# A change to a kernel

A Trainium2 kernel in raw Bass. Each change is traced through the code before it is run; then its result is given, and at the end why.

## The inputs

From the reference program:

~~~python
D_MODEL = 1024
BATCH = 1
SEQ = 256
DEPTH = 2
MLSTM_INNER = 2 * D_MODEL
MLSTM_HEADS = 4
MLSTM_HEAD_DIM = MLSTM_INNER // MLSTM_HEADS
MLSTM_CONV = 4
QKV_BLOCK = 4
MLSTM_CHUNK = 128
S5_GROUP = 16
S5_GROUPS = D_MODEL // S5_GROUP
S5_STATE = 64
S5_CHUNK = 128
DT_MIN = 0.001
DT_MAX = 0.1
D_FF = 2816
N_EXPERTS = 8
TOP_K = 2
N_EVEN = (DEPTH + 1) // 2
N_ODD = DEPTH // 2
DEEPNORM_ALPHA = (2 * DEPTH) ** 0.25
DEEPNORM_BETA = (8 * DEPTH) ** -0.25
LN_EPS = 1e-5
GRID_W = 64
CTX_LEN = 256
N_MIXERS = 3
EPS = 1e-6
ROPE_BASE = 10000.0
Q_BLOCK = 128
N_MOD = 6
MLA_HEADS = 8
MLA_NOPE = 128
MLA_ROPE = 64
MLA_V = 128
MLA_Q_RANK = 384
MLA_KV_RANK = 256
HG_HEADS = 8
HG_DK = D_MODEL // HG_HEADS
HG_DV = D_MODEL // HG_HEADS
HG_CHUNK = 64
DF_HEADS = 8
DF_DQK = D_MODEL // (2 * DF_HEADS)
DF_DV = 2 * DF_DQK
D_FF_2 = -(-(8 * D_MODEL) // (3 * 256)) * 256
N_MLA = (DEPTH + N_MIXERS - 1) // N_MIXERS
N_HG = (DEPTH + N_MIXERS - 2) // N_MIXERS
N_DF = DEPTH // N_MIXERS
def setup_inputs(seed=0):
    out = dict(first_inputs(seed))
    for name, value in second_inputs(seed + 1).items():
        if name != "x":
            out[name + "_2"] = value
    return out
def setup_inputs(seed=0):
    import zlib
    import numpy as np
    out = dict(_drawn_inputs(seed))
    spreads = {}
    factors = {'ada_b': 3.279,
     'ln_mix_g': 2.729,
     'ln_mix_b': 2.83,
     'ln_ffn_g': 2.924,
     'ln_ffn_b': 2.824,
     'mlstm_conv_b': 6.962,
     'mlstm_norm_w': 8.0,
     'mlstm_skip': 8.0,
     's5_lambda_re': 64.0,
     's5_lambda_im': 40.512,
     's5_b_re': 64.0,
     's5_b_im': 64.0,
     's5_c_re': 46.016,
     's5_c_im': 64.0,
     's5_log_dt': 55.424,
     's5_b_glu': 6.132,
     'norm1_w_2': 7.053,
     'norm2_w_2': 6.452,
     'mla_q_norm_w_2': 8.0,
     'mla_kv_norm_w_2': 8.0,
     'mla_qn_w_2': 8.0,
     'mla_qr_w_2': 8.0,
     'mla_kn_w_2': 8.0,
     'mla_kr_w_2': 8.0,
     'hg_o_norm_w_2': 27.082}
    for name, (base, spread) in spreads.items():
        noise = np.random.default_rng([zlib.crc32(name.encode()), seed]).standard_normal(out[name].shape)
        drawn = base * np.exp(spread * noise) if base else spread * noise
        out[name] = jnp.asarray(drawn.astype(out[name].dtype))
    for name, factor in factors.items():
        out[name] = (out[name] * factor).astype(out[name].dtype)
    return out
~~~

## The kernel

This version passes the check below. Parts that the changes do not touch are left out, as marked.

~~~python
from contextlib import ExitStack
import numpy as np
import concourse.bass as bass
from concourse import mybir
P = 128
F32 = mybir.dt.float32
ALU = mybir.AluOpType
ACT = mybir.ActivationFunctionType
AX = mybir.AxisListType
D = 1024
T = 256
DC = D // P
# ... lines 13 to 18 left out
DH = DI // NH
# ... lines 20 to 22 left out
FC = FF // P
FSTEPS = FC // 2
NE = 8
SLOTS = 96
QUADS = NE * FC // 4
SG, SP_, SH = 64, 64, 16
SL = T
NPAIR = SG // 2
AH = 8
NOPE, ROPE = 128, 64
QR, KVR = 384, 256
ATT_SCALE = (NOPE + ROPE) ** -0.5
RING = 6
SLOT = 2048
NB = 4
BANK = 512
LEVELS = [1, 2, 4, 8, 16, 32, 64]
ADA_STAGES = {"a": (0, 6), "b": (6, 18), "c": (24, 24)}
def shape_constants():
    p = np.arange(P)
    parts = {}
    def put(name, a):
        full = np.zeros((P, a.shape[1]), np.float32)
        full[: a.shape[0]] = a
        parts[name] = full
# ... lines 48 to 56 left out
    put("before", np.tile((np.arange(NE)[None] < np.arange(NE)[:, None]).reshape(1, -1), (P, 1)))
    rows = T // 64
    row = np.repeat(np.arange(rows, dtype=np.float32), 64)
    col = np.tile(np.arange(64, dtype=np.float32), rows)
    inv = np.power(np.float32(10000.0), -np.arange(0, 32, 2, dtype=np.float32) / np.float32(32)).astype(np.float32)
    ar, ac = row[:, None] * inv, col[:, None] * inv
    ang = np.concatenate([ar, ar, ac, ac], axis=-1).astype(np.float32)
    put("rope_cos", np.cos(ang).T)
    put("rope_sin", np.sin(ang).T)
    rot = np.zeros((ROPE, ROPE), np.float32)
# ... lines 67 to 71 left out
    put("rotT", rot.T)
    masks = [np.eye(P, dtype=bool)]
    for b in LEVELS:
        same = p[:, None] // (2 * b) == p[None] // (2 * b)
# ... lines 76 to 82 stand in the diff
        at += a.shape[1]
    return np.concatenate(list(parts.values()), 1).astype(np.float32), where
def reserve(counts):
    first, n = {}, 0
# ... lines 87 to 95 left out
def ended_by(q):
    return [e for e in range(NE) if (FC * (e + 1) - 1) // 4 == q]
# ... lines 98 to 143 left out
TILES = [("ada_a", 12), ("m_in", 16), ("ada_b", 36), ("m_out", 8), ("ffn0", 3 * FSTEPS), ("ada_c", 48), ("glu", 8),
         ("moe", 3 * FSTEPS * NE), ("mla_in", 3), ("mla_uq", 3), ("mla_ukv", 2), ("mla_o", 4),
         ("ffn2", 34), ("hg_z", 8), ("hg_q", 4), ("hg_i", 4), ("hg_g", 4), ("hg_o", 4),
         ("ffn3", 3 * FSTEPS)]
# ... lines 148 to 156 stand in the diff
        ("ffn3", 2 * FSTEPS), ("outT", 4)]
def build_program(nc, w, const, out):
    _, cols = shape_constants()
    tile_of, job_of = reserve(TILES), reserve(JOBS)
    with ExitStack() as ctx:
        signals = {}
        def S(name):
            if name not in signals:
                signals[name] = ctx.enter_context(nc.semaphore(name))
            return signals[name]
        def sb(name, shape, scope=ctx):
            return scope.enter_context(nc.sbuf_tensor(name, shape, F32))
        loaded = [S(f"slot_loaded{i}") for i in range(RING)]
        tile_begun = S("tile_begun")
        bank_full = [S(f"bank_full{i}") for i in range(NB)]
        bank_out = [S(f"bank_out{i}") for i in range(NB)]
        psum = ctx.enter_context(nc.psum_tensor("psum", [P, 8, BANK], F32))
        ring = sb("ring", [P, RING, SLOT])
# ... lines 175 to 177 left out
        xT = sb("xT", [P, DC, T])
        mod = sb("mod", [P, 4, 48, 2])
        mod1 = sb("mod1", [P, 4, 48, 2])
# ... lines 181 to 192 left out
        ident, ones = c_("ident"), c_("ones")
# ... lines 194 to 199 left out
        def wait_tile(pe, t, it=None, per=0):
            more = sum(n for m, n in more_loads.items() if m <= t and m % RING == t % RING)
            pe.wait_ge(loaded[t % RING], val(16 * (t // RING + 1 + more), it, 16 * (per // RING)))
        def wait_free(pe, j, it=None, per=0):
            if it is not None or j // NB > 0:
                pe.wait_ge(bank_out[j % NB], val(j // NB, it, per // NB))
        def wait_full(eng, j, it=None, per=0):
            eng.wait_ge(bank_full[j % NB], val(j // NB + 1, it, per // NB))
        def full(ins, j):
            ins.then_inc(bank_full[j % NB], 1)
        def out_of(ins, j):
            ins.then_inc(bank_out[j % NB], 1)
        def wait_out(eng, j, it=None, per=0):
            eng.wait_ge(bank_out[j % NB], val(j // NB + 1, it, per // NB))
        def bank(j):
            return psum[:, j % NB, :]
# ... lines 216 to 233 left out
        def step_of(it, j, g):
            return j if it is None else it * g + j
# ... lines 236 to 275 left out
        work = ExitStack()
# ... lines 277 to 284 left out
        earlier, slots = order_[:, 0], order_[:, 1]
# ... lines 286 to 300 left out
        res = xm.rearrange("p c t -> p (c t)")[:, 0:DC * T].rearrange("p (c t) -> p c t", t=T)
# ... lines 302 to 305 left out
        work = ExitStack()
# ... lines 307 to 323 left out
        def turn(k, p):
            return rot[:, :, k, bass.ds(p, 1), :].rearrange("p h o t -> p o h t").broadcast_to([P, 2, 2, SL // 2])
        def halves_of(a):
            return a.rearrange("p k (h t) -> p k h t", h=2)
        work = ExitStack()
        gate_bc = sb("gate_bc", [P, NE, T], work)
        gate8 = sb("gate8", [P, T], work)
        lg = sb("lg", [P, 8, 2, NE], work)
        cmp_ = sb("cmp_", [P, 2, 2, NE, NE], work)
        place = sb("place", [P, 2, NE], work)
        crowd = sb("crowd", [P, NE], work)
        gather = sb("gather", [P, 2, NE, SLOTS], work)
# ... lines 336 to 341 stand in the diff
        wgather = sqr.rearrange("p c t -> p (c t)")[:, 0:2 * NE * SLOTS].rearrange("p (a e s) -> p a e s", a=2, e=NE)
        zflat = zs.rearrange("p c t -> p (c t)")
        q_sil = zflat[:, 0:3 * P].rearrange("p (r f) -> p r f", r=3)
        q_hid = zflat[:, 3 * P:6 * P].rearrange("p (r f) -> p r f", r=3)
        q_hidT = zflat[:, 6 * P:12 * P].rearrange("p (b r s) -> p b r s", b=2, r=3)
        y_quarters = zflat[:, 8 * T:8 * T + 3 * T].rearrange("p (r n) -> p r n", r=3)
        all_hid = zflat[:, 0:8 * T].rearrange("p (b g t) -> p b g t", b=2, g=4)
        all_sil = zflat[:, 8 * T:12 * T].rearrange("p (g t) -> p g t", g=4)
        TURNED, SPREAD, DOWN = 3, NB, NB + 2
# ... lines 351 to 354 left out
        ctxT = sb("ctxT", [P, DC, T], second)
        norm_gain = sb("norm_gain", [P, DC, 2], second)
        halves = (xT, ctxT)
        work = ExitStack()
# ... lines 359 to 378 left out
        def item_of(m):
            kind, h, n = MLA_ITEMS[m]
            rows = ROPE if kind in ("qr", "kr") else P
            weight = {"cq": "mla_q_norm_w_2", "ckv": "mla_kv_norm_w_2", "kr": "mla_kr_w_2", "qn": "mla_qn_w_2",
                      "qr": "mla_qr_w_2", "kn": "mla_kn_w_2"}[kind]
            slots = {"cq": (0, 1, 2), "ckv": (0, 1), "kr": (2,)}.get(kind, (m % 3,))
            return kind, h, n, rows, mla_buf[kind], weight, slots
        work = ExitStack()
# ... lines 387 to 390 left out
        work = ExitStack()
# ... lines 392 to 407 left out
        def queries(h, a, b):
            at = h * T + a * P
            return span(ework2, at, [[2 * b, P // (2 * b)], [AH * T + b, 2], [1, b]])
        def att_blocks(g, cross):
            s, t = (1, 0) if cross else (0, 0)
            at = s * AH * T2 + 2 * g * T2 + T + t
# ... lines 414 to 425 left out
        def _(sp):
            def load(t, width, shape, src, it=None, per=0):
                if it is not None or t >= RING:
                    sp.wait_ge(tile_begun, val(t - RING + 2, it, per))
                dst = ring[:, t % RING, 0:width]
                for pattern, dims in shape:
                    dst = dst.rearrange(pattern, **dims)
                sp.dma_start(dst, src).then_inc(loaded[t % RING], 16)
            def load_cols(t, mat, n0, n, k0=0, kc=DC, it=None, per=0):
                src = mat[k0 * P:(k0 + kc) * P].rearrange("(c p) n -> p c n", p=P)[:, :, bass.ds(n0, n)]
                load(t, kc * n, [("p (c n) -> p c n", dict(c=kc))], src, it, per)
            def load_rows(t, mat, k0, it=None, per=0):
                src = mat[bass.ds(k0, 2 * P)].rearrange("(c p) n -> p c n", p=P)
# ... lines 439 to 445 stand in the diff
                    for j in range(6):
                        body(it, j)
            def ffn(t0, gate, up, down, steps=FSTEPS):
                def pair(t, s, it):
                    e = s // FSTEPS if steps > FSTEPS else 0
                    for i, mat in enumerate((gate, up)):
                        rows = mat[bass.ds(e * D, D)] if steps > FSTEPS else mat
                        load_cols(t + i, rows, (s % FSTEPS) * 256, 256, it=it, per=6)
                pair(t0, 0, None)
                def body(it, j):
                    s = step_of(it, j, 2)
                    t = t0 + 2 + 3 * j
                    pair(t, s + 1, it)
                    load_rows(t + 2, down, s * 256, it=it, per=6)
                repeat(sp, steps - 1, 2, body)
                load_rows(t0 + 3 * steps - 1, down, (steps - 1) * 256)
# ... lines 462 to 474 left out
            def stage_mlstm():
                t0 = tile_of["m_in"]
# ... lines 477 to 480 left out
                t0 = tile_of["m_out"]
# ... lines 482 to 486 left out
            def stage_s5():
# ... lines 488 to 491 left out
                t0, glu = tile_of["glu"], w["s5_w_glu"][0]
# ... lines 493 to 495 left out
            def stage_moe():
                w13, down = w["moe_w13"][0], w["moe_w2"][0]
                def gate_up_part(t, dst, q, i, g0, n):
                    e, c = chunk_at(q, g0)
                    src = w13[e, 2 * i * P:2 * (i + 1) * P].rearrange("(k p) (u n) -> p k u n", p=P, u=2)
                    for u in range(2):
                        sp.dma_start(dst[:, :, u, g0 * P:(g0 + n) * P], src[:, :, u, c * P:(c + n) * P]
                                     ).then_inc(loaded[t % RING], 16)
                for n, (kind, q, i) in enumerate(EXPERT_TILES):
# ... lines 505 to 509 left out
                    sp.wait_ge(tile_begun, t - RING + 2)
# ... lines 511 to 516 left out
            def stage_mla():
                sp.wait_ge(S("experts_done"), 1)
                sp.dma_start(ctx_tok, w["ctx_2"][0].rearrange("(a p) d -> p a d", p=P)).then_inc(S("ctx_in"), 16)
                mat, t = w["mla_w_in_2"][0], tile_of["mla_in"]
# ... lines 521 to 523 left out
                mat, t = w["mla_w_uq_2"][0], tile_of["mla_uq"]
                for i in range(3):
                    load_cols(t + i, mat, 576 * i, 576 if i < 2 else 384, kc=QR // P)
                mat, t = w["mla_w_ukv_2"][0], tile_of["mla_ukv"]
# ... lines 528 to 531 left out
            def stage_ffn2():
                t0 = tile_of["ffn2"]
# ... lines 534 to 538 left out
                for i in range(12):
                    k0 = 4 * (i % 6)
                    load_cols(t0 + 22 + i, w["ffn_w2_2"][0], 512 * (i // 6), 512, k0=k0, kc=min(4, FC - k0))
            def stage_hg():
                mat = w["hg_w_in_2"][0]
# ... lines 544 to 574 left out
        def _(pe):
            def mm_pair(t, j, src, kc=DC, start=True, stop_=True, it=None, per_t=0, per_j=0, width=256, before=None):
# ... lines 577 to 579 left out
                for n in range(2):
                    for k in range(kc):
                        if before is not None and n == 0:
                            before(k)
                        last = pe.matmul(bank(j)[:, n * T:(n + 1) * T],
                                         tile[:, k * width + n * P:k * width + (n + 1) * P], src(k),
                                         start=start and k == 0, stop=stop_ and k == kc - 1)
                        if n == 0 and k == 0:
                            last.then_inc(tile_begun, 1)
                full(last, j)
            def stats(j, src, n, width=T, rows=P):
                wait_free(pe, j)
                for k in range(n):
                    last = pe.matmul(bank(j)[0:rows, 0:width], ones[0:rows, 0:rows], src(k), start=k == 0, stop=k == n - 1)
                full(last, j)
            def turn(j, srcs, rows=P):
                wait_free(pe, j)
                for i, src in enumerate(srcs):
                    n = src.shape[0]
                    m = src.free_size()
                    last = pe.transpose(bank(j)[0:m, i * P:i * P + n], src, ident[0:n, 0:n])
# ... lines 601 to 609 stand in the diff
            def ada_step(stage, s, who, n):
                if s == 0:
                    pe.wait_ge(S("csil_ready"), 1)
                    if stage != "b":
                        pe.matmul(psum[:, 6, :], zeros[:], cst[:, 0:BANK], start=True, stop=True)
# ... lines 615 to 627 stand in the diff
            def ada_end(stage, n):
                ada_columns(stage, ADA_STAGES[stage][1] - 1, n).then_inc(S("mods_full"), 1)
            def token_sums(j, src, blocks, ready, first=True):
                for c in range(DC):
                    ready(c)
                    for a in blocks:
                        last = pe.matmul(bank(j)[:, a:a + 1], src(c, a), ones[:, 0:1], start=first and c == 0 and a == blocks[0],
                                         stop=c == DC - 1, skip_group_check=True)
                return last
            def spread_inverse(j, n):
                wait_free(pe, j)
                for a in range(n):
                    last = pe.matmul(bank(j)[:, a * P:(a + 1) * P], inverse_std[:, a:a + 1].broadcast_to([P, P]), ident,
                                     start=True, stop=True)
                full(last, j)
# ... lines 643 to 663 left out
            def ffn(name, steps, ready):
                hid = ffn_bufs[name][0]
                t0, j0 = tile_of[name], job_of[name]
                mm_pair(t0, j0, lambda k: act_in[:, k], before=ready)
                mm_pair(t0 + 1, j0 + 1, lambda k: act_in[:, k])
                def down(t, i, it, last_step=False):
                    wait_tile(pe, t, it, 6)
                    wait_out(pe, j0 + 2 * i + 1, it, 4)
                    for n in range(DC):
                        for k in range(2):
                            last = pe.matmul(psum[:, NB + n // 2, (n % 2) * T:(n % 2 + 1) * T],
                                             ring[:, t % RING, k * D + n * P:k * D + (n + 1) * P],
                                             hid[:, i % 2, k], start=False, stop=last_step and k == 1,
                                             skip_group_check=True)
# ... lines 678 to 712 left out
            def stage_mlstm():
# ... lines 714 to 719 left out
                for c in range(IC):
# ... lines 721 to 726 left out
                    if c % 4 == 3:
# ... lines 728 to 733 left out
                        if c == IC - 1:
                            last.then_inc(S("gates_full"), 1)
# ... lines 736 to 777 left out
                for h in range(NH):
# ... lines 779 to 791 left out
                    for g in range(2):
                        wait_free(pe, j + 2 + g)
                        for e in range(2):
                            for s in range(2):
                                at = h * DH + (2 * g + e) * P
# ... lines 797 to 827 left out
            def stage_s5():
# ... lines 829 to 863 left out
                for j in range(8):
                    mm_pair(tile_of["glu"] + j, job_of["glu"] + j, lambda k: gT[:, k])
                layer_norm(2, lambda g: pe.wait_ge(S("ln_sum_ready"), 4 + g + 1))
            def stage_moe():
                j = job_of["router"]
                wait_free(pe, j)
                for a in range(2):
                    for k in range(DC):
                        if a == 0:
                            pe.wait_ge(S("moe_in_ready"), k + 1)
                        last = pe.matmul(bank(j)[:, a * NE:(a + 1) * NE], act_in[:, k, a * P:(a + 1) * P], router_w[:, k],
                                         start=k == 0, stop=k == DC - 1)
                full(last, j)
# ... lines 877 to 886 stand in the diff
                for a, lhs in ((0, ones), (1, earlier)):
                    pe.matmul(bank(j)[:, NE:2 * NE], lhs, chosen[:, a], start=a == 0, stop=a == 1)
# ... lines 889 to 917 stand in the diff
                        for r in range(3):
                            for k in range(2):
                                for g in range(4):
                                    at = chunk_at(q, g)[0] * SLOTS + 32 * r
                                    last = pe.matmul(psum[32 * g:32 * g + 32, r, 0:2 * P].rearrange("p (u n) -> p u n", u=2),
                                                     xe[:, 2 * i + k, at:at + 32], tile[:, k, :, g * P:(g + 1) * P],
                                                     start=i == 0 and k == 0, stop=i == 3 and k == 1, skip_group_check=True)
# ... lines 925 to 928 left out
                    def turn_hidden(q):
                        for r in range(3):
                            pe.wait_ge(S("moe_hidden"), 3 * q + r + 1)
                            last = pe.transpose(psum[:, TURNED, r * P:(r + 1) * P], q_hid[:, r], ident)
                        last.then_inc(S("moe_turned"), 1)
                    def down(t, q, i):
                        wait_tile(pe, t)
# ... lines 936 to 943 stand in the diff
                                    last = pe.matmul(psum[32 * b:32 * b + 32, DOWN + r // 2, (r % 2) * T:(r % 2 + 1) * T],
                                                     q_hidT[:, q % 2, r, 32 * g:32 * g + 32], ring[:, t % RING, a:a + T],
                                                     start=c == 0 and r != 1, stop=c == FC - 1, skip_group_check=True)
                                    if (g % 2, r, b) == (0, 0, 0):
# ... lines 948 to 950 left out
                    def spread(e):
                        pe.wait_ge(S("moe_y_turned"), 16 * 12 * (e + 1))
                        for g in range(4):
                            pe.wait_ge(S("spread_out"), 4 * e + g + 1)
                            for n in range(2):
                                last = pe.matmul(psum[:, SPREAD + g % 2, n * T:(n + 1) * T],
                                                 ye[0:SLOTS, (2 * g + n) * P:(2 * g + n + 1) * P],
                                                 scatterT[0:SLOTS, e], start=True, stop=True)
                            last.then_inc(S("spread_full"), 1)
                    for n, (kind, q, i) in enumerate(EXPERT_TILES):
# ... lines 961 to 965 left out
                        else:
                            down(t, q, i)
                            if i == (0 if two_experts(q) else 1) and q + 1 < QUADS:
# ... lines 969 to 976 stand in the diff
                    for n, (kind, q, i) in enumerate(EXPERT_TILES):
                        t = tile_of["moe"] + n
                        wait_tile(pe, t)
                        if kind == "gate_up":
                            if i == 0 and q:
                                pe.wait_ge(S("all_hidden"), q)
                            tile = ring[:, t % RING].rearrange("p (k u n) -> p k u n", k=2, u=2)
                            for k in range(2):
                                for u in range(2):
                                    for g in range(4):
                                        last = pe.matmul(psum[:, g, u * T:(u + 1) * T], tile[:, k, u, g * P:(g + 1) * P],
                                                         act_in[:, 2 * i + k], start=i == 0 and k == 0 and u == 0,
                                                         stop=i == 3 and k == 1, skip_group_check=True)
# ... lines 990 to 993 left out
                        else:
                            pe.wait_ge(S("all_hidden"), q + 1)
                            for k in range(2):
                                for m in range(DC):
                                    last = pe.matmul(psum[:, NB + m // 2, (m % 2) * T:(m % 2 + 1) * T],
                                                     ring[:, t % RING, k * D + m * P:k * D + (m + 1) * P],
                                                     all_hid[:, q % 2, 2 * i + k], start=False, stop=False,
                                                     skip_group_check=True)
# ... lines 1002 to 1007 stand in the diff
                with pe.Else():
                    few_tokens()
                pe.wait_ge(S("ctx_in"), 16)
                for g in range(4):
                    turn(job_of["ctxT"] + g, [ctx_tok[:, a, (2 * g + d) * P:(2 * g + d + 1) * P]
                                              for d in range(2) for a in range(2)])
                layer_norm(3, lambda g: pe.wait_ge(S("ln_sum_ready"), 8 + g + 1))
            def mm_wide(j, t, col0, rows, src, kc, width, first, before=None):
                wait_free(pe, j)
                for k in range(kc):
                    if before is not None:
                        before(k)
                    at = k * width + col0
                    last = pe.matmul(bank(j)[0:rows], ring[:, t % RING, at:at + rows], src(k), start=k == 0, stop=k == kc - 1)
# ... lines 1022 to 1039 left out
            def stage_mla():
                rms2(0, rms_sq)
                for key in MLA_SEQ:
# ... lines 1043 to 1053 left out
                    name, h, n, rows, dst, weight, slots = item_of(m)
# ... lines 1055 to 1058 left out
                    if name in ("cq", "ckv", "kr"):
                        n0 = c + {"cq": 0, "ckv": 3, "kr": 5}[name]
# ... lines 1061 to 1116 left out
            def stage_ffn2():
                rms2(1, rms_sq2)
                t0, j0 = tile_of["ffn2"], job_of["ffn2"]
# ... lines 1120 to 1135 left out
                for i in range(12):
                    t, k0 = t0 + 22 + i, 4 * (i % 6)
# ... lines 1138 to 1142 left out
                    kc = min(4, FC - k0)
# ... lines 1144 to 1151 left out
            def stage_hg():
# ... lines 1153 to 1174 left out
                def gates(i):
# ... lines 1176 to 1223 left out
                for h in range(AH):
# ... lines 1225 to 1228 left out
                    for d in range(2):
                        last = pe.matmul(o, state[:, d, h, T:T + P], (qf, qb)[d][:, h], start=False, stop=d == 1,
                                         skip_group_check=True)
# ... lines 1232 to 1273 left out
        def _(act):
# ... lines 1275 to 1277 left out
            def layer_norm(i):
                for g in range(4):
                    act.wait_ge(S("ln_centred"), 4 * i + g + 1)
                    act.activation(sqr[:, 2 * g:2 * g + 2], res[:, 2 * g:2 * g + 2], ACT.Square).then_inc(S("ln_sq_ready"), 1)
                j = job_of[f"ln{i}"] + 1
                root(j, inverse_std[:, 0:2], bank(j)[:, 0:2], D, ln_eps)
            def mod_rows_out(stage, s):
                act.wait_ge(tile_begun, tile_of[f"ada_{stage}"] + 2 * s + 2)
                act.activation(mod_rows, psum[:, 6, :], ACT.Copy).then_inc(S("mod_rows_out"), 1)
# ... lines 1287 to 1387 left out
            def stage_s5():
# ... lines 1389 to 1393 left out
                for i in range(4):
                    j = job_of["glu"] + 2 * i + 1
                    wait_full(act, j)
                    if i >= 2:
                        wait_out(act, job_of["glu"] + 2 * (i - 2))
# ... lines 1399 to 1403 left out
            def stage_moe():
                act.wait_ge(S("logits_ready"), 1)
                act.activation(lg[:, 1], lg[:, 1], ACT.Exp).then_inc(S("exp_logits_ready"), 1)
                for g in range(4):
# ... lines 1408 to 1432 stand in the diff
                                act.dma_start(ye[32 * r:32 * r + 32, b * T:(b + 1) * T], y_quarters[32 * b:32 * b + 32, r]
                                              ).then_inc(S("moe_y_turned"), 16)
                    for q in range(QUADS):
                        for r in range(3):
# ... lines 1437 to 1441 left out
                        act.activation(q_hidT[:, q % 2].rearrange("p r s -> p (r s)"), psum[:, TURNED, 0:3 * P], ACT.Copy
                                       ).then_inc(S("moe_hidden_turned"), 1)
                    y_out(NE - 1)
                def all_tokens():
# ... lines 1446 to 1451 stand in the diff
                with act.Else():
                    few_tokens()
                for g in range(4):
                    j = job_of["ctxT"] + g
                    wait_full(act, j)
                    out_of(act.activation(ctxT[:, 2 * g:2 * g + 2], bank(j).rearrange("p (a t) -> p a t", a=2), ACT.Copy), j)
                layer_norm(3)
                act.activation(rms_sq[:, :, T:T2], ctxT[:], ACT.Square)
# ... lines 1460 to 1472 left out
            def stage_mla():
                rms2(0, rms_sq, lambda c: act.wait_ge(S("x2_ready"), c // 2 + 1), (0,))
                rms2_ctx(0, 2, 0)
                def item_root(m):
                    n, rows = item_of(m)[2:4]
# ... lines 1478 to 1482 left out
                for kind, m, c in MLA_SEQ:
# ... lines 1484 to 1487 left out
                    elif kind == "P":
                        name, h, n, rows, dst, weight, slots = item_of(m)
                        wait_full(act, j)
                        if slots[c] in last_use:
                            wait_full(act, mla_job["S", last_use[slots[c]], 0])
                        last_use[slots[c]] = m
                        at = c if n > 1 else h
# ... lines 1495 to 1538 left out
            def stage_hg():
# ... lines 1540 to 1559 left out
                def gates(i):
# ... lines 1561 to 1563 left out
                def keys(lev):
# ... lines 1565 to 1570 left out
                    act.activation(hi_half(ek, b), hi_half(kf[:, 1, :, 0:T], b), ACT.Copy).then_inc(S("ek_ready"), 1)
# ... lines 1572 to 1608 left out
        def _(dve):
# ... lines 1610 to 1728 left out
            def stage_mlstm():
# ... lines 1730 to 1738 left out
                dve.wait_ge(S("gates_full"), 1)
# ... lines 1740 to 1881 left out
            def stage_s5():
# ... lines 1883 to 1894 left out
                def pair(c, i):
# ... lines 1896 to 1898 left out
                    dve.wait_ge(bank_full[j % NB], c + (j // NB + 1))
# ... lines 1900 to 1948 left out
            def stage_moe():
                j = job_of["router"]
                wait_full(dve, j)
                logit, ex, m1, rank, tot, wt = (lg[:, i] for i in (0, 1, 2, 3, 4, 6))
                out_of(dve.tensor_copy(logit, bank(j)[:, 0:2 * NE].rearrange("p (a e) -> p a e", a=2)), j)
                dve.drain()
                dve.tensor_reduce(m1[:, :, 0:1], logit, AX.X, ALU.max)
                dve.drain()
                dve.tensor_tensor(ex, logit, m1[:, :, 0:1].broadcast_to([P, 2, NE]), ALU.subtract
                                  ).then_inc(S("logits_ready"), 1)
                lj = logit[:, :, None, :].broadcast_to([P, 2, NE, NE])
                le = logit[:, :, :, None].broadcast_to([P, 2, NE, NE])
                before = c_("before").rearrange("p (e j) -> p e j", e=NE)[:, None].broadcast_to([P, 2, NE, NE])
                dve.tensor_tensor(cmp_[:, 0], lj, le, ALU.is_gt)
                dve.tensor_tensor(cmp_[:, 1], lj, le, ALU.is_equal)
                dve.drain()
                dve.tensor_tensor(cmp_[:, 1], cmp_[:, 1], before, ALU.mult)
                dve.drain()
                dve.tensor_tensor(cmp_[:, 0], cmp_[:, 0], cmp_[:, 1], ALU.add)
# ... lines 1968 to 1974 stand in the diff
                dve.drain()
                dve.tensor_reduce(tot[:, :, 0:1], ex, AX.X, ALU.add)
                dve.drain()
                dve.reciprocal(tot[:, :, 0:1], tot[:, :, 0:1])
                dve.drain()
                dve.tensor_tensor(wt, ex, tot[:, :, 0:1].broadcast_to([P, 2, NE]), ALU.mult
                                  ).then_inc(S("top2_ready"), 1)
# ... lines 1982 to 2008 stand in the diff
                        dve.drain()
                        for g in range(4):
                            dve.wait_ge(S("spread_full"), 4 * e + g + 1)
                            dve.tensor_tensor(res[:, 2 * g:2 * g + 2], res[:, 2 * g:2 * g + 2],
                                              psum[:, SPREAD + g % 2].rearrange("p (a t) -> p a t", a=2), ALU.add
                                              ).then_inc(S("spread_out"), 1)
                    for q in range(QUADS):
                        for r in range(3):
                            dve.wait_ge(S("moe_silu"), 3 * q + r + 1)
                            dve.tensor_tensor(q_hid[:, r], q_sil[:, r], psum[:, r, P:2 * P], ALU.mult
# ... lines 2019 to 2032 stand in the diff
                            dve.tensor_tensor(all_sil[:, g], all_sil[:, g], gate_bc[:, chunk_at(q, g)[0]], ALU.mult)
                        dve.drain()
                        dve.tensor_tensor(all_hid[:, q % 2], all_sil, psum[:, 0:4, T:2 * T], ALU.mult
                                          ).then_inc(S("all_hidden"), 1)
# ... lines 2037 to 2039 left out
                is_crowded = dve.value_load(crowded[0:1, 0:1], min_val=0, max_val=1)
# ... lines 2041 to 2045 left out
            def rms2(i, m, norm, shift, dst):
                gain = col(norm, 0, DC)[:, :, None].broadcast_to([P, DC, 2])
                dve.tensor_tensor(norm_gain[:], mod1[:, m, shift + DC:shift + 2 * DC], gain, ALU.mult)
# ... lines 2049 to 2064 left out
            def stage_mla():
                rms2(0, 2, "norm1_w_20", 0, [a2[:, :, 0:T], a2[:, :, T:T2]])
                for kind, m, c in MLA_SEQ:
                    if kind != "S":
                        continue
                    name, h, n, rows, dst, weight, slots = item_of(m)
# ... lines 2071 to 2115 left out
            def stage_ffn2():
                rms2(1, 2, "norm2_w_20", 24, [a2[:, :, 0:T], a2[:, :, T:T2]])
                j0 = job_of["ffn2"]
                def body(it, i):
                    for n in range(2):
# ... lines 2121 to 2123 left out
                        at = val(2 * i + n, it, 6)
# ... lines 2125 to 2212 left out
            def stage_ffn3():
                rms2(3, 3, "norm2_w_21", 24, [act_in[:]])
                hidden_steps("ffn3", FSTEPS)
                for c in range(DC):
                    if c % 2 == 0:
                        dve.wait_ge(S("ffn3_sum"), c // 2 + 1)
                    dve.scalar_tensor_tensor(xT[:, c], psum[:, NB + c // 2, (c % 2) * T:(c % 2 + 1) * T],
                                             mod[:, 3, 40 + c, 0:1], xT[:, c], ALU.mult, ALU.add).then_inc(S("x_final"), 1)
# ... lines 2221 to 2231 left out
        def _(pool):
# ... lines 2233 to 2239 left out
            pool.wait_ge(S("gates_full"), 1)
# ... lines 2241 to 2304 left out
            for kind, m, c in MLA_SEQ:
                if kind == "S":
                    name, h, n, rows, dst, weight, slots = item_of(m)
# ... lines 2308 to 2355 left out
~~~

## The check

Each version is built for the chip and then run in the instruction-level simulator with its race detector on. The run must end, and the outputs must be finite and agree with the reference within bounds. A version can fail by a data race, a semaphore race, a deadlock, NaN or inf, wrong values, a read of memory that it has not written, or a refusal by the build. The simulator fills memory that was never written with NaN and refuses most reads of bytes that still belong to an earlier tile.

## Change 1, to the kernel above

~~~diff
--- before.py
+++ after.py
@@ -76,7 +76,7 @@
         masks.append(same & (p[:, None] // b != p[None] // b))
     put("levels", np.concatenate(masks, 1).astype(np.float32))
     put("earlier", (p[:, None] < p[None]).astype(np.float32))
-    put("slots", np.tile(p[None], (P, 1)))
+    put("slots", np.tile(p[None] + 1, (P, 1)))
     where, at = {}, 0
     for name, a in parts.items():
         where[name] = (at, at + a.shape[1])
@@ -148,9 +148,7 @@
 JOBS = [("params", 5), ("xT", 4), ("m_fold", 4), ("m_in", 16), ("m_qk", 16), ("m_fsel", 1),
         ("m_v", 8), ("m_cT", 1), ("m_rows", NH), ("m_head", 4 * NH),
         ("m_out", 4), ("ln0", 3), ("ffn0", 2 * FSTEPS), ("ln1", 3), ("s_bT", 4), ("s_cT", 4),
-        ("s_pair", NPAIR), ("glu", 8), ("ln2", 3), ("router", 1), ("u_tok", 4), ("gateT", 1),
-        ("places", 1), ("gates", 4), ("scatterT", 4), ("gather", 16),
-        ("ctxT", 4), ("ln3", 3), ("rms0", 2),
+        ("s_pair", NPAIR), ("glu", 8), ("ln2", 3), ("router", 1), ("u_tok", 4), ("places", 1), ("ctxT", 4), ("ln3", 3), ("rms0", 2),
         ("mla_seq", len(MLA_SEQ)), ("rope", AH + 1), ("attn", len(ATTN_SEQ)), ("mla_o", 8), ("rms1", 2),
         ("ffn2", 4 * FSTEPS), ("rms2", 2), ("hg_z", 16), ("hg_q", 4), ("hg_i", 8), ("hg_g0", 1),
         ("hg_g1", 1), ("hg_wk", 8), ("hg_g2", 1), ("hg_state", 4), ("hg_g3", 1), ("hg_sums", 1), ("hg_spread", 4), ("hg_o", 4), ("rms3", 2),
@@ -336,6 +334,7 @@
         scatterT = sb("scatterT", [P, NE, T], work)
         xe = sb("xe", [P, DC, NE * SLOTS], work)
         ye = sb("ye", [P, D], work)
+        last_scatter = sb("last_scatter", [P, 3, T], work)
         crowded = work.enter_context(nc.sbuf_tensor("crowded", [P, 1], mybir.dt.int32))
         work.close()
         u_tok = zs[:, 8:16].rearrange("p c t -> p (c t)").rearrange("p (a d) -> p a d", a=2)
@@ -439,7 +438,8 @@
                 load(t, 2 * D, [("p (c n) -> p c n", dict(c=2))], src, it, per)
             def ada(t0, mat, n0, tiles):
                 def body(it, j):
-                    load_cols(t0 + j, mat, step_of(it, j, 6) * 256 + n0, 256, it=it, per=6)
+                    s = step_of(it, j // 2, 3)
+                    load_cols(t0 + j, mat, s * BANK + n0, BANK, k0=4 * (j % 2), kc=4, it=it, per=6)
                 for j in range(6):
                     body(None, j)
                 with sp.Fori(1, tiles // 6) as it:
@@ -601,9 +601,8 @@
                 full(last, j)
             def ada_columns(stage, s, n):
                 pe.wait_ge(S("mod_rows_out"), ADA_STAGES[stage][0] + s + 1)
-                swapped = (tile_of[f"ada_{stage}"] + 2 * s) % RING == RING - 1
                 for m in range(4):
-                    at = (4 * s + (m + 2 * swapped) % 4) * n + (24 if stage == "b" else 0)
+                    at = (4 * s + m) * n + (24 if stage == "b" else 0)
                     last = pe.matmul(psum[:, 7, at:at + n], mod_rows[:, m * P:(m + 1) * P], c_("partial")[:, 0:n],
                                      start=True, stop=True)
                 return last
@@ -615,13 +614,12 @@
                 else:
                     ada_columns(stage, s - 1, n)
                 t = tile_of[f"ada_{stage}"] + 2 * s
-                wait_tile(pe, t)
-                wait_tile(pe, t + 1)
-                slots = ring[:, 0:RING:RING - 1] if t % RING == RING - 1 else ring[:, t % RING:t % RING + 2]
                 for k in range(DC):
+                    if k % 4 == 0:
+                        wait_tile(pe, t + k // 4)
                     g = 32 * (k % 4)
                     last = pe.matmul(psum[g:g + n, 6, :], csil[:, k, who:who + n],
-                                     slots[:, :, k * 256:(k + 1) * 256],
+                                     ring[:, (t + k // 4) % RING, (k % 4) * BANK:(k % 4 + 1) * BANK],
                                      start=k < 4, stop=k >= 4, skip_group_check=True)
                     if k in (0, DC - 1):
                         last.then_inc(tile_begun, 1)
@@ -877,10 +875,9 @@
                 for g in range(4):
                     a, c0 = g // 2, 4 * (g % 2)
                     turn(job_of["u_tok"] + g, [act_in[:, c0 + i, a * P:(a + 1) * P] for i in range(4)])
-                pe.wait_ge(S("top2_ready"), 1)
-                turn(job_of["gateT"], [lg[:, 6, 0], lg[:, 6, 1]])
                 j = job_of["places"]
                 pe.wait_ge(S("order_in"), 16)
+                pe.wait_ge(S("chosen_ready"), 1)
                 wait_free(pe, j)
                 chosen = lg[:, 3]
                 pe.matmul(bank(j)[:, 0:NE], earlier, chosen[:, 0], start=True, stop=True)
@@ -889,29 +886,29 @@
                 for a in range(2):
                     last = pe.matmul(bank(j)[:, 2 * NE:3 * NE], ones, chosen[:, a], start=a == 0, stop=a == 1)
                 full(last, j)
-                wait_out(pe, job_of["gateT"])
                 for g in range(4):
-                    j = job_of["gates"] + g
-                    wait_free(pe, j)
-                    for i in range(2):
-                        last = pe.matmul(bank(j)[:, i * T:(i + 1) * T],
-                                         ident[0:NE, 2 * g + i:2 * g + i + 1].broadcast_to([NE, P]), gate8[0:NE],
-                                         start=True, stop=True)
-                    full(last, j)
-                pe.wait_ge(S("slots_ready"), 1)
-                for g in range(4):
-                    turn(job_of["scatterT"] + g, [wgather[:, a, 2 * g + i] for i in range(2) for a in range(2)])
-                wait_out(pe, job_of["u_tok"] + 3)
-                for g in range(16):
-                    j, c, e4 = job_of["gather"] + g, g // 2, 4 * (g % 2)
-                    wait_free(pe, j)
-                    for a in range(2):
-                        last = pe.matmul(bank(j)[:, 0:4 * SLOTS], u_tok[:, a, c * P:(c + 1) * P],
-                                         gather[:, a, e4:e4 + 4].rearrange("p e s -> p (e s)"), start=a == 0, stop=a == 1)
-                    full(last, j)
-                wait_out(pe, job_of["gather"] + 15)
-                wait_out(pe, job_of["gather"] + 14)
+                    wait_out(pe, job_of["u_tok"] + g)
+                wait_out(pe, j)
+                def gather_tokens():
+                    pe.wait_ge(S("gather_ready"), 1)
+                    for g in range(16):
+                        c, e4 = g // 2, 4 * (g % 2)
+                        if g >= 4:
+                            pe.wait_ge(S("gathered_out"), g - 3)
+                        for a in range(2):
+                            last = pe.matmul(psum[:, g % 4, 0:4 * SLOTS], u_tok[:, a, c * P:(c + 1) * P],
+                                             gather[:, a, e4:e4 + 4].rearrange("p e s -> p (e s)"), start=a == 0, stop=a == 1)
+                        last.then_inc(S("gathered"), 1)
+                    pe.wait_ge(S("wgather_ready"), 1)
+                    for g in range(4):
+                        for i in range(2):
+                            for a in range(2):
+                                at = i * T + a * P
+                                last = pe.transpose(psum[0:SLOTS, NB + g, at:at + P], wgather[:, a, 2 * g + i], ident)
+                        last.then_inc(S("scatterT_full"), 1)
+                    pe.wait_ge(S("gathered_out"), 16)
                 def few_tokens():
+                    gather_tokens()
                     def gate_up(t, q, i):
                         wait_tile(pe, t)
                         tile = ring[:, t % RING].rearrange("p (k u n) -> p k u n", k=2, u=2)
@@ -936,8 +933,8 @@
                         pe.wait_ge(S("moe_hidden_turned"), q + 1)
                         for g in (2 * i, 2 * i + 1):
                             e, c = chunk_at(q, g)
-                            if c == 0 and e:
-                                pe.wait_ge(S("moe_y_out"), e)
+                            if c == 0:
+                                pe.wait_ge(*((S("moe_y_out"), e) if e else (S("scatterT_out"), 4)))
                             for r in range(3):
                                 for b in range(4):
                                     a = (g % 2) * D + b * T
@@ -969,8 +966,29 @@
                                 turn_hidden(q + 1)
                                 for e in ended_by(q - 1):
                                     spread(e)
-                    spread(NE - 1)
+                    pe.wait_ge(S("last_scatter_in"), 16 * 12)
+                    pe.wait_ge(S("moe_y_out"), NE)
+                    for r in range(3):
+                        for n in range(2):
+                            for b in range(4):
+                                rows = slice(32 * b, 32 * b + 32)
+                                last = pe.matmul(psum[:, b, n * T:(n + 1) * T], y_quarters[rows, r, n * P:(n + 1) * P],
+                                                 last_scatter[rows, r], start=r == 0 and n == 0, stop=r == 2,
+                                                 skip_group_check=True)
+                    last.then_inc(S("last_spread"), 1)
                 def all_tokens():
+                    pe.wait_ge(S("top2_ready"), 1)
+                    for a in range(2):
+                        last = pe.transpose(psum[0:NE, 0, a * P:(a + 1) * P], lg[:, 6, a], ident)
+                    last.then_inc(S("gateT_full"), 1)
+                    pe.wait_ge(S("gate8_ready"), 1)
+                    for g in range(4):
+                        for i in range(2):
+                            last = pe.matmul(psum[:, g, i * T:(i + 1) * T],
+                                             ident[0:NE, 2 * g + i:2 * g + i + 1].broadcast_to([NE, P]), gate8[0:NE],
+                                             start=True, stop=True)
+                        last.then_inc(S("gates_full"), 1)
+                    pe.wait_ge(S("gates_out"), 4)
                     for b in range(4):
                         pe.matmul(psum[:, NB + b, :], zeros[:], cst[:, 0:BANK],
                                   start=True, stop=False, skip_group_check=True)
@@ -1002,6 +1020,7 @@
                                     if k == 0 and m == 0:
                                         last.then_inc(tile_begun, 1)
                     last.then_inc(S("all_summed"), 1)
+                pe.wait_ge(S("crowded_ready"), 1)
                 is_crowded = pe.value_load(crowded[0:1, 0:1], min_val=0, max_val=1)
                 with pe.If(is_crowded != 0):
                     all_tokens()
@@ -1408,25 +1427,31 @@
                     j = job_of["u_tok"] + g
                     wait_full(act, j)
                     out_of(act.activation(u_tok[:, g // 2, (g % 2) * BANK:(g % 2 + 1) * BANK], bank(j), ACT.Copy), j)
-                act.wait_ge(S("slots_ready"), 1)
-                for g in range(4):
-                    j = job_of["scatterT"] + g
-                    wait_full(act, j)
-                    out_of(act.activation(scatterT[0:SLOTS, 2 * g:2 * g + 2],
-                                          bank(j)[0:SLOTS].rearrange("p (e t) -> p e t", e=2), ACT.Copy), j)
-                for g in range(16):
-                    j = job_of["gather"] + g
-                    wait_full(act, j)
-                    out_of(act.activation(xe[:, g // 2, (g % 2) * 4 * SLOTS:(g % 2 + 1) * 4 * SLOTS],
-                                          bank(j)[:, 0:4 * SLOTS], ACT.Copy), j)
                 def few_tokens():
+                    for g in range(16):
+                        act.wait_ge(S("gathered"), g + 1)
+                        act.activation(xe[:, g // 2, (g % 2) * 4 * SLOTS:(g % 2 + 1) * 4 * SLOTS],
+                                       psum[:, g % 4, 0:4 * SLOTS], ACT.Copy).then_inc(S("gathered_out"), 1)
+                    for g in range(4):
+                        act.wait_ge(S("scatterT_full"), g + 1)
+                        act.activation(scatterT[0:SLOTS, 2 * g:2 * g + 2],
+                                       psum[0:SLOTS, NB + g].rearrange("p (e t) -> p e t", e=2), ACT.Copy
+                                       ).then_inc(S("scatterT_out"), 1)
                     def y_out(e):
                         act.wait_ge(S("moe_y_full"), e + 1)
                         act.activation(y_quarters.rearrange("p r n -> p (r n)"),
                                        psum[:, DOWN:DOWN + 2].rearrange("p b n -> p (b n)")[:, 0:3 * T], ACT.Copy
                                        ).then_inc(S("moe_y_out"), 1)
+                        if e == NE - 1:
+                            return
                         if e:
                             act.wait_ge(S("spread_full"), 4 * e)
+                        else:
+                            act.wait_ge(S("scatterT_out"), 4)
+                            for r in range(3):
+                                for b in range(4):
+                                    act.dma_start(last_scatter[32 * b:32 * b + 32, r], scatterT[32 * r:32 * r + 32, NE - 1]
+                                                  ).then_inc(S("last_scatter_in"), 16)
                         act.wait_ge(S("moe_y_out"), e + 1)
                         for r in range(3):
                             for b in range(4):
@@ -1446,6 +1471,7 @@
                     for q in range(QUADS):
                         act.wait_ge(S("all_full"), q + 1)
                         act.activation(all_sil, psum[:, 0:4, 0:T], ACT.Silu).then_inc(S("all_silu"), 1)
+                act.wait_ge(S("crowded_ready"), 1)
                 is_crowded = act.value_load(crowded[0:1, 0:1], min_val=0, max_val=1)
                 with act.If(is_crowded != 0):
                     all_tokens()
@@ -1968,7 +1994,7 @@
                 dve.drain()
                 dve.tensor_reduce(rank[:, :, :, None], cmp_[:, 0], AX.X, ALU.add)
                 dve.drain()
-                dve.tensor_scalar(rank, rank, 1.5, None, ALU.is_lt)
+                dve.tensor_scalar(rank, rank, 1.5, None, ALU.is_lt).then_inc(S("chosen_ready"), 1)
                 dve.wait_ge(S("exp_logits_ready"), 1)
                 dve.drain()
                 dve.tensor_tensor(ex, ex, rank, ALU.mult)
@@ -1982,27 +2008,21 @@
                 j = job_of["places"]
                 dve.wait_ge(S("order_in"), 16)
                 wait_full(dve, j)
-                dve.tensor_copy(place[:], bank(j)[:, 0:2 * NE].rearrange("p (a e) -> p a e", a=2))
-                out_of(dve.tensor_reduce(crowd[:, 0:1], bank(j)[:, 2 * NE:3 * NE], AX.X, ALU.max), j)
-                dve.drain()
-                dve.tensor_scalar(crowded[:], crowd[:, 0:1], 0.5, None, ALU.is_gt)
-                for a in range(2):
-                    for e in range(NE):
-                        dve.tensor_scalar(gather[:, a, e], slots[:, 0:SLOTS], place[:, a, e:e + 1], rank[:, a, e:e + 1],
-                                          ALU.is_equal, ALU.mult)
-                        dve.tensor_scalar(wgather[:, a, e], slots[:, 0:SLOTS], place[:, a, e:e + 1], wt[:, a, e:e + 1],
-                                          ALU.is_equal, ALU.mult)
-                dve.drain().then_inc(S("slots_ready"), 1)
-                j = job_of["gateT"]
-                wait_full(dve, j)
-                out_of(dve.tensor_copy(gate8[0:NE], bank(j)[0:NE, 0:T]), j)
-                for g in range(4):
-                    j = job_of["gates"] + g
-                    wait_full(dve, j)
-                    out_of(dve.tensor_copy(gate_bc[:, 2 * g:2 * g + 2], bank(j).rearrange("p (e t) -> p e t", e=2)), j)
+                dve.tensor_reduce(crowd[:, 0:1], bank(j)[:, 2 * NE:3 * NE], AX.X, ALU.max)
+                out_of(dve.scalar_tensor_tensor(place[:], bank(j)[:, 0:2 * NE].rearrange("p (a e) -> p a e", a=2), 1.0, rank,
+                                                ALU.add, ALU.mult), j)
+                dve.drain()
+                dve.tensor_scalar(crowded[:], crowd[:, 0:1], SLOTS + 0.5, None, ALU.is_gt).then_inc(S("crowded_ready"), 1)
+                def per_choice(v):
+                    return v[:, :, :, None].broadcast_to([P, 2, NE, SLOTS])
+                slot_at = slots[:, None, None, 0:SLOTS].broadcast_to([P, 2, NE, SLOTS])
+                dve.tensor_tensor(gather[:], slot_at, per_choice(place[:]), ALU.is_equal).then_inc(S("gather_ready"), 1)
+                dve.drain()
+                dve.tensor_tensor(wgather, gather[:], per_choice(wt), ALU.mult).then_inc(S("wgather_ready"), 1)
                 dve.drain()
                 def few_tokens():
                     dve.memset(res[:], 0.0)
+                    dve.wait_ge(S("scatterT_out"), 4)
                     for i in range(2):
                         dve.drain().then_inc(S("spread_out"), 1)
                     def add(e):
@@ -2019,14 +2039,26 @@
                                               ).then_inc(S("moe_hidden"), 1)
                         for e in ended_by(q - 2):
                             add(e)
-                    add(NE - 1)
+                        if q == QUADS - 3:
+                            dve.drain()
+                            for c in range(DC):
+                                dve.scalar_tensor_tensor(res[:, c], res[:, c], mod1[:, 1, 40 + c, 0:1], xT[:, c],
+                                                         ALU.mult, ALU.add)
+                    dve.wait_ge(S("last_spread"), 1)
                     dve.drain().then_inc(S("experts_done"), 1)
                     for c in range(DC):
-                        last = dve.scalar_tensor_tensor(res[:, c], res[:, c], mod1[:, 1, 40 + c, 0:1], xT[:, c],
-                                                        ALU.mult, ALU.add)
+                        last = dve.scalar_tensor_tensor(res[:, c], psum[:, c // 2, (c % 2) * T:(c % 2 + 1) * T],
+                                                        mod1[:, 1, 40 + c, 0:1], res[:, c], ALU.mult, ALU.add)
                         if c % 2:
                             last.then_inc(S("ln_sum_ready"), 1)
                 def all_tokens():
+                    dve.wait_ge(S("gateT_full"), 1)
+                    dve.tensor_copy(gate8[0:NE], psum[0:NE, 0, 0:T]).then_inc(S("gate8_ready"), 1)
+                    for g in range(4):
+                        dve.wait_ge(S("gates_full"), g + 1)
+                        dve.tensor_copy(gate_bc[:, 2 * g:2 * g + 2], psum[:, g].rearrange("p (e t) -> p e t", e=2)
+                                        ).then_inc(S("gates_out"), 1)
+                    dve.drain()
                     for q in range(QUADS):
                         dve.wait_ge(S("all_silu"), q + 1)
                         for g in range(4):
~~~

### Trace

1. Hunks in order.
 - Constants: "slots" becomes 1..128 in every row.
 - JOBS: gateT, gates, scatterT and gather are removed (1 + 4 + 4 + 16 = 25 jobs), so later numbers move.
 - SBUF: `last_scatter` [P, 3, T] is added, 3 KiB per partition.
 - SP `ada`: a tile holds four k-chunks by 512 columns.
 - PE `ada_columns` and `ada_step`: no swap; the slot is taken per k half.
 - PE router: waits on `chosen_ready`; gateT and gates leave the common path.
 - PE `gather_tokens`: banks 0-3 and 4-7; `gather_ready`, `gathered`, `gathered_out`, `wgather_ready`, `scatterT_full`.
 - PE `down`: first wait on `scatterT_out`. PE tail: last expert spread into banks 0-3 with `last_spread`. PE `all_tokens`: gateT and gates on raw banks; `gates_full`, `gates_out`.
 - `crowded_ready` on PE and ACT; ACT evacuations and last-scatter DMAs.
 - DVE: `chosen_ready`, places, threshold `SLOTS + 0.5`, whole-tensor one-hots, early residual, final sum out of PSUM, gate copies in `all_tokens`.

2. Ada tiles. For j = 0, 1 the loader takes s = 0 with k0 = 0 and 4; for j = 5, s = 2 and k0 = 4; at it = 1, j = 0, s = 3. Width is 4 * 512 = 2048 = SLOT. PE reads slot `(t + k // 4) % RING` at `(k % 4) * BANK`, which matches. Can a slot be overwritten early? Load t+6 waits for `tile_begun` t+2, which is the k = 7 matmul, after every read of tiles t and t+1. Load t+5 waits for t+1, which is k = 0 and follows all of step s-1. Both halves have their own `wait_tile`. The output columns are now in order, so dropping `swapped` is right. Closed.

3. One-hots. place becomes (count + 1) * chosen, so 0 for an unchosen pair and 1.. for a chosen one; slots run 1..96, so 0 never matches. `scalar_tensor_tensor` has one PSUM input and one SBUF input, which is allowed. `dve.drain()` stands between place and gather, and between gather and wgather. wt was written before, with `wait_full` and drains between. Closed.

4. Which branch? Column sums in `2 * NE:3 * NE` are tokens per expert. The old threshold 0.5 always chose `all_tokens`; the new 96.5 chooses `few_tokens` when no expert has over 96 of 512 assignments (mean 64). The data are not on the page, so both branches need tracing.

5. Entry to raw banks. Assuming plain numbering, u_tok is four consecutive jobs and covers all of banks 0-3, and places follows. PE does `wait_out` on all five, so banks 0-3 are empty at the branch. `crowded_ready` orders the int32 flag for PE and ACT. DVE drains before its own load. Closed.

6. `gather_tokens`. Group g = 4 reuses bank 0 after `gathered_out` 1; g = 15 reuses bank 3 after 12. The u_tok writers are covered by the `wait_out` calls. Banks 4-7 receive scatterT; SPREAD = 4, 5 waits on `spread_out`, which DVE gives only after `scatterT_out` 4, and DOWN = 6, 7 waits on `scatterT_out` 4 when e = 0 and c = 0. Gate-up into banks 0-2 follows `gathered_out` 16. Closed.

7. Early residual. The ends are q = 38 for e = 6 and q = 43 for e = 7. DVE adds e = 6 at q = 40; at q = 41 = QUADS - 3 it drains and folds in xT. No further add touches res. Closed.

8. Last spread operands. y_quarters rows 32b hold channels b*T.., and last_scatter repeats rows 32r of scatterT for each b. Row tiles b write different banks b, so the row-tile rule of the Trainium skill's page on PSUM is kept. start at r = 0, n = 0 clears the bank's bits; n = 1 then overwrites its own columns. `last_scatter_in` 16 * 12 is the sum of 12 DMAs and is waited in full. The earlier readers of banks 0-3 are behind `moe_y_out` NE. Closed on the write side.

9. Who frees banks 0-3 after the last spread? DVE executes:
 `dve.wait_ge(S("last_spread"), 1)`
 `dve.drain().then_inc(S("experts_done"), 1)`
 then for c = 0..7 reads `psum[:, c // 2, ...]`, which is banks 0, 0, 1, 1, 2, 2, 3, 3. So `experts_done` rises before these reads. SP waits on `experts_done` 1 and starts the ctx_tok DMA, which gives `ctx_in` 16. PE leaves the branch, waits on `ctx_in` 16, and runs `turn(job_of["ctxT"] + g, ...)` for g = 0..3.

10. Does `wait_free` in `turn` hold PE? It needs bank_out of j // NB, the outs of all earlier jobs in that bank. The raw spread is not a job and increments no bank_out. By plain numbering u_tok is 159..162, places 163 and ctxT 164..167: bank 0 needs 41, met by job 160, and the last, bank 3, needs 41, met by 163. PE has already waited for those outs. Any four consecutive ctxT jobs cover banks 0-3 whatever the offset. `ln_sum_ready` is waited on only later, in `layer_norm(3, ...)`. So nothing orders DVE's reads of banks 0-3 before PE's transposes into them.

11. Could the DMA's duration hide it? That is time, not order. No semaphore runs from the DVE reads to the PE writes. In the earlier `few_tokens` the loop after `experts_done` read only SBUF (res, mod1, xT), so its placement was harmless there; the change put PSUM behind it. The skill's PSUM page says two engines in one bank and quadrant collide without arbitration and must be guarded by semaphore. The suspicion stands.

12. The other branch, `all_tokens`. The name `gates_full` already exists: in stage_mlstm PE does `last.then_inc(S("gates_full"), 1)` at c = IC - 1, and DVE waits for 1 there. `S` returns the same semaphore, so it stands at 1 on entry. DVE's wait for g + 1 = 1 passes at once, and bank 0 is read before or during PE's gate matmuls; g = 1 passes after the first group, and so on, one group too early each time. This too is an unordered PSUM access between PE and DVE.

13. Remaining places. `gate8_ready` orders gate8, and the PE matmul into bank 0 waits behind it. `last_scatter` has a writer for all 128 partitions and 3 r before its read. Left-out lines that depend on a job's bank parity cannot be judged.

14. Weighing. Each branch has its own unordered PE/DVE access to PSUM: in `few_tokens`, ctxT transposes against the final residual reads of banks 0-3; in `all_tokens`, gate matmuls against copies let through by the reused `gates_full`. The first is missing an edge on every schedule, even where the ctx DMA happens to arrive late. The forecast is a data race found by the detector; a stale value or semaphore complaint from the `gates_full` reuse ranks below it.

Verdict before the run: it fails with a data race (chance of passing: 9 in 100).

### Result

The version failed with a data race.

~~~text
PsumBankConflict: PSUM bank conflict (core 0): PE WRITE(psum) and the earlier DVE READ(psum) both use PSUM bank 0, partitions 0-31, and nothing orders them: the earlier instruction is DVE instruction #782 and engine PE is only synchronized with DVE instructions through #780.
Prior Instruction I-21320 : DVE TensorScalarPtr out=[dt.float32@xm_set+256:[[4160, 128], [1, 256]]] in=[dt.float32@psum_set+256:[[4096, 128], [1, 256]], dt.float32@mod1_set+178:[[384, 128], [1, 1]], dt.float32@xm_set+256:[[4160, 128], [1, 256]]] op0=AluOpType.mult reverse0=False op1=AluOpType.add reverse1=False apply_transpose=False is_tensor_scalar_addr=False is_scalar_tensor_tensor=True is_tensor_tensor_scan=False negate_second_output=False  update:S[ln_sum_ready]++1
Current Instruction I-15537 :  PE Matmult wait:S[bank_out0]>=41 out=[dt.float32@psum_set:[[4096, 128], [1, 128]]] in=[dt.float32@cst_set:[[2604, 128], [1, 128]], dt.float32@qr_set:[[4096, 128], [1, 128]]] start_tensor_calc=True stop_tensor_calc=True is_transpose=True tile_size=(128, 128) tile_position=(0, 0) 
~~~

## Trying a fix

Step 9 found it: DVE #782 is the c = 1 residual read of bank 0, after the experts_done drain; PE's ctxT transpose, let in by bank_out0 >= 41, knows DVE only through #780. Step 12's reused gates_full is mended too.

~~~diff
--- before.py
+++ after.py
@@ -988,5 +988,5 @@
                                              ident[0:NE, 2 * g + i:2 * g + i + 1].broadcast_to([NE, P]), gate8[0:NE],
                                              start=True, stop=True)
-                        last.then_inc(S("gates_full"), 1)
+                        last.then_inc(S("gateT_full"), 1)
                     pe.wait_ge(S("gates_out"), 4)
                     for b in range(4):
@@ -2046,5 +2046,5 @@
                                                          ALU.mult, ALU.add)
                     dve.wait_ge(S("last_spread"), 1)
-                    dve.drain().then_inc(S("experts_done"), 1)
+                    dve.drain()
                     for c in range(DC):
                         last = dve.scalar_tensor_tensor(res[:, c], psum[:, c // 2, (c % 2) * T:(c % 2 + 1) * T],
@@ -2052,9 +2052,10 @@
                         if c % 2:
                             last.then_inc(S("ln_sum_ready"), 1)
+                    dve.drain().then_inc(S("experts_done"), 1)
                 def all_tokens():
                     dve.wait_ge(S("gateT_full"), 1)
                     dve.tensor_copy(gate8[0:NE], psum[0:NE, 0, 0:T]).then_inc(S("gate8_ready"), 1)
                     for g in range(4):
-                        dve.wait_ge(S("gates_full"), g + 1)
+                        dve.wait_ge(S("gateT_full"), g + 2)
                         dve.tensor_copy(gate_bc[:, 2 * g:2 * g + 2], psum[:, g].rearrange("p (e t) -> p e t", e=2)
                                         ).then_inc(S("gates_out"), 1)
~~~

The drain that raises experts_done now follows all eight PSUM reads, so SP, the ctx_in DMA and PE come after them. The loop waits on nothing behind that signal, so no cycle forms. The first drain stays for res. In all_tokens, gateT_full counts 1 for the transposes and 2 to 5 for the gate groups, with no new semaphore. The remaining risk is a fault in later or left-out code that the first race hid. Chance of passing: 85 in 100.

The patched version passed the check.

The run confirms that raising `experts_done` after the eight residual reads closes the race in `few_tokens`; the patched version was not run on a chip. The patch cures the fault and gives up the overlap of those reads with the context load. The `gateT_full` hunks in `all_tokens` were not run, since `few_tokens` was taken, and are not proven. That this name has no other use in left-out lines is assumed.

## Why change 1 failed

By the Trainium skill's PSUM page, two engines must be kept apart by bank and quadrant. A raw use of a bank raises no `bank_out`, so `wait_free` does not see it and another signal has to cover it. Before the change, the loop after `experts_done` in `few_tokens` read only SBUF, so the early signal exposed no bank there.

The second fault, in `all_tokens`, has its own rule: a wait for at least a count needs a semaphore whose earlier increments are in that count.

On a chip, by the same page, an overlap raises `PSUM_COLLISION` and can return wrong data. Whether it would occur was not run: the 1 MiB context load, with about 2 µs fixed cost, probably outlasts the reads.

The trace in hindsight. Steps 9 and 10 decided it, and they hold. The wait that the message prints fits the numbering assumed in step 10, although `reserve` is left out. The residual read out of PSUM bank 0 shows that `few_tokens` ran, which settles the doubt in step 4. The old threshold of 0.5 always took `all_tokens`, so the old `few_tokens` was not run by this check. The second fault, in step 12, stands in the code: `gates_full` is already 1 from `stage_mlstm`.

To carry over. When a closing sum is changed to read PSUM directly, check that the signal releasing the next stage comes after those reads, or that the bank's next writer waits on something they raise.
